# A change to a kernel

A Trainium2 kernel in raw Bass. Each change is traced through the code before it is run; then its result is given, and at the end why.

## The inputs

From the reference program:

~~~python
D_MODEL = 1024
BATCH = 1
SEQ = 512
DEPTH = 1
HEAD_DIM = 64
D_MIX = D_MODEL
RG_WIDTH = 3 * D_MIX // 8
HG_WIDTH = 3 * D_MIX // 8
SC_WIDTH = D_MIX - RG_WIDTH - HG_WIDTH
RG_HEADS = RG_WIDTH // HEAD_DIM
HG_HEADS = HG_WIDTH // HEAD_DIM
RG_CONV = 4
SC_CONV = 3
FFN_CONV = 3
RG_C = 8.0
HG_CHUNK = 64
D_FF = 2816
PLE_DIM = 256
EPS = 1e-6
PROJ_SIZES = [RG_WIDTH, RG_WIDTH,
              HG_WIDTH, HG_WIDTH, HG_WIDTH, HG_WIDTH,
              SC_WIDTH, SC_WIDTH, SC_WIDTH]
N_PROJ = sum(PROJ_SIZES)
PROJ_SPLITS = [int(s) for s in np.cumsum(PROJ_SIZES)[:-1]]
CHUNK = 64
Q_BLOCK = 128
NORM_EPS = 1e-6
MLA_HEADS = 8
MLA_Q_RANK = 384
MLA_KV_RANK = 256
MLA_NOPE = 64
MLA_ROPE = 32
MLA_QK_DIM = MLA_NOPE + MLA_ROPE
MLA_V = 64
ROPE_THETA = 10000.0
FOX_HEADS = 8
FOX_HEAD_DIM = 64
FOX_WIDTH = FOX_HEADS * FOX_HEAD_DIM
SSM_HEADS = 16
SSM_HEAD_DIM = 64
SSM_INNER = SSM_HEADS * SSM_HEAD_DIM
SSM_GROUPS = 2
SSM_STATE = 128
SSM_CONV = 4
N_BRANCH = 3
def setup_inputs(seed=0):
    out = dict(first_inputs(seed))
    for name, value in second_inputs(seed + 1).items():
        if name != "x":
            out[name + "_2"] = value
    return out
def setup_inputs(seed=0):
    import zlib
    import numpy as np
    out = dict(_drawn_inputs(seed))
    spreads = {}
    factors = {'rg_b_r': 8.0,
     'rg_b_i': 8.0,
     'mix_out_gain': 3.052,
     'norm_ffn_gain': 3.954,
     'norm_mix_g_2': 3.354,
     'b_gate_2': 8.0,
     'mla_q_norm_g_2': 8.0,
     'mla_kv_norm_g_2': 8.0,
     'mla_q_gain_2': 8.0,
     'mla_k_gain_2': 8.0,
     'fox_q_gain_2': 8.0,
     'fox_k_gain_2': 8.0,
     'ssm_conv_b_2': 22.966,
     'ssm_D_2': 200.0,
     'ssm_norm_g_2': 18.958,
     'norm_ffn_g_2': 12.221,
     'ffn_conv_b_2': 23.913}
    for name, (base, spread) in spreads.items():
        noise = np.random.default_rng([zlib.crc32(name.encode()), seed]).standard_normal(out[name].shape)
        drawn = base * np.exp(spread * noise) if base else spread * noise
        out[name] = __import__('jax').numpy.asarray(drawn.astype(out[name].dtype))
    for name, factor in factors.items():
        out[name] = (out[name] * factor).astype(out[name].dtype)
    return out
~~~

## The kernel

This version passes the check below. Parts that the changes do not touch are left out, as marked.

~~~python
from contextlib import ExitStack
import numpy as np
import concourse.bass as bass
from concourse import mybir
F32 = mybir.dt.float32
F32R = mybir.dt.float32r
I32 = mybir.dt.int32
ACT = mybir.ActivationFunctionType
ALU = mybir.AluOpType
AX = mybir.AxisListType.X
P = 128
S = 512
NT = S // P
D = 1024
KD = D // P
DFF = 2816
NF = DFF // P
EPS = 1e-6
HD = 64
# ... lines 20 to 25 stand in the diff
COL_KROPE = MLA_Q + MLA_KV
COL_FOX = COL_KROPE + ROPE
FOX = 512
COL_F = COL_FOX + 3 * FOX
COL_Z = COL_F + 8
SSM = 1024
# ... lines 32 to 86 left out
def counted(names):
    return {n: i + 1 for i, n in enumerate(names.split())}
SMALL_W = 80
SS_DVE = counted("v dl packed tok xdw0 h0 yt0 ysum0 y0 xdw1 h1 yt1 ysum1 y1")
SS_ACT = counted("raw e silu pexp dec bt0 bt1")
SS_PE = counted("tok turned0 states0 yoff0 yturned0 turned1 states1 yoff1 yturned1")
MP_ACT = counted("squares trig")
MP_DVE = counted("swaps angles krot")
MP_PE = counted("kswap")
TWO_PI = 2 * np.pi
TWO_PI_PARTS = [6.28125, 0.0019340515136718750, 1.255665914e-06]
PI_BELOW = 3.1415925
ROUNDING = 12582912.0
def inv_freq():
# ... lines 101 to 106 stand in the diff
NORM_N = dict(NORMS)
LO_BEFORE = {name: sum(n for m, n in NORMS[:i] if m != "final") for i, (name, _) in enumerate(NORMS)}
STREAMED = ("ffn1", "final", "ffn2")
SQ_BASE = {name: sum(n for m, n in NORMS[:i] if m not in STREAMED) for i, (name, _) in enumerate(NORMS)}
NORM_BASE = {name: sum(n for _, n in NORMS[:i]) for i, (name, _) in enumerate(NORMS)}
X_IN, X_WOUT1, X_DOWN1, X_PLE, X_WOUT2, X_DOWN2 = 0, 8, 16, 24, 32, 40
# ... lines 113 to 119 stand in the diff
    ctx = ExitStack()
    with ctx:
        def sem(name):
            return ctx.enter_context(nc.semaphore(name))
        base = -(-nc.sbuf_base // 64) * 64
# ... lines 125 to 132 left out
        WHI = fixed("WHI", [P, 2, WT], F32R)
        WLO = fixed("WLO", [P, 2, WT], F32R)
        HHI = fixed("HHI", [P, KD, S], F32R)
        HLO = fixed("HLO", [P, KD, S], F32R)
# ... lines 137 to 139 left out
        BONES = fixed("BONES", [P, P])
# ... lines 141 to 145 left out
        PRM = fixed("PRM", [P, 5 * P])
        EPSC = fixed("EPSC", [P, 1])
        CNEG = fixed("CNEG", [P, 2, RG])
        LOWB = fixed("LOWB", [P, 2, HG])
        SOFT = fixed("SOFT", [P, 4, RG])
# ... lines 151 to 155 left out
        R = fixed("R", [P, S])
# ... lines 157 to 163 left out
        Z = at("Z", 0, [P, N_PROJ, S])
        YP = at("YP", 48, [P, KD, S])
# ... lines 166 to 174 left out
        HQ = at("HQ", 71, [P, S])
        HK = at("HK", 73, [P, S])
        HG_ = at("HG_", 75, [P, S])
# ... lines 178 to 187 left out
        SQ1 = at("SQ1", 0, [P, KD, S])
# ... lines 189 to 260 left out
        x_acc, s_signs = sem("x_acc"), sem("s_signs")
        ss_dve, ss_act, ss_pe = sem("ss_dve"), sem("ss_act"), sem("ss_pe")
        s_rows, s_dec, s_spill, s_pos = sem("s_rows"), sem("s_dec"), sem("s_spill"), sem("s_pos")
        s_abc = [sem("s_abc0"), sem("s_abc1")]
        h_dfree, h_d, h_e, h_m, h_y = (sem(f"h_{x}") for x in "dfree d e m y".split())
        a_s, a_mx, a_exp, a_t, a_pt, a_pv, a_o = (sem(f"a_{x}") for x in "s mx exp t pt pv o".split())
        a_ready = sem("a_ready")
        s_frow = [sem("s_frow0"), sem("s_frow1")]
        q_sq, q_ms, q_r, q_done, v_out = (sem(x) for x in "q_sq q_ms q_r q_done v_out".split())
        o_t, o_hi, o_lo = sem("o_t"), sem("o_hi"), sem("o_lo")
        mp_act, mp_dve, mp_pe = sem("mp_act"), sem("mp_dve"), sem("mp_pe")
        mh_p, mh_sq, mh_free, mh_ms, mh_r, mh_qk, mh_v, mh_va = (sem(f"mh_{x}") for x in "p sq free ms r qk v va".split())
        g_sig, g_mid, g_sum, g_hi, g_lo = (sem(f"g_{x}") for x in "sig mid sum hi lo".split())
        s_oa = sem("s_oa")
        s_reload, s_fcols = sem("s_reload"), sem("s_fcols")
        PS = ctx.enter_context(nc.psum_tensor("PS", [P, 8, S], F32))
        s_raw = [sem("s_raw0"), sem("s_raw1")]
        s_hi, s_lo, s_started = sem("s_hi"), sem("s_lo"), sem("s_started")
        s_chunk, s_bank_free = sem("s_chunk"), sem("s_bank_free")
        n_sq, n_ms, n_r, n_h, n_hi, n_lo = (sem(f"n_{x}") for x in "sq ms r h hi lo".split())
        s_x, n_sum = sem("s_x"), sem("n_sum")
        s_const, s_mask, s_zeroed, s_params, s_pt, s_ptc, s_setup_a, s_setup_v = (
            sem(x) for x in "s_const s_mask s_zeroed s_params s_pt s_ptc s_setup_a s_setup_v".split())
        s_xin, s_xt, s_small = sem("s_xin"), sem("s_xt"), sem("s_small")
# ... lines 285 to 291 stand in the diff
        s_ot, s_oc, s_out = sem("s_ot"), sem("s_oc"), sem("s_out")
        def f32(t):
            return t.bitcast(F32)
        def wtile(tensor, slot, kts, cols, offset=0):
            return tensor[:, slot, offset:offset + kts * cols].rearrange("p (k n) -> p k n", n=cols)
        def rows(w):
# ... lines 298 to 300 left out
        def _(sp):
            def load(t, slot, kts, cols, src):
                if not isinstance(t, int) or t >= 2:
                    sp.wait_ge(s_lo, t - 1)
                half = kts // 2
                for k in (slice(0, half), slice(half, kts)):
# ... lines 307 to 313 left out
            def ffn(n):
# ... lines 315 to 321 left out
                with sp.Fori(0, 2) as i:
                    for half in range(2):
                        for part, (k0, kts) in enumerate(DOWN_PARTS):
                            j = 3 * half + part
                            col = sp.snap(i * 512 + half * 256)
# ... lines 327 to 511 left out
        def _(act):
            def hi_at(t):
# ... lines 514 to 516 left out
                act.activation(WHI[:, t % 2, :], WRAW[:, t % 2, :], ACT.Copy).then_inc(s_hi, 1)
            def hi_in_loop(i, per, t):
                act.wait_ge(s_raw[t % 2], i * (per // 2 * PER_LOAD) + PER_LOAD * (t // 2 + 1))
                act.wait_ge(s_started, i * per + t)
                act.activation(WHI[:, t % 2, :], WRAW[:, t % 2, :], ACT.Copy).then_inc(s_hi, 1)
            def norm(name, src, ready, scratch, width, to=None):
# ... lines 523 to 526 left out
                act.preload_act_table_set(LOG_EXP)
                for c in range(0 if name in STREAMED else n):
                    act.wait_ge(*ready(c))
                    act.activation(scratch[:, c, :], src(c), ACT.Square).then_inc(n_sq, 1)
                act.wait_ge(n_ms, use + 1)
                act.activation(LNT[:], PS[:, 4, :], ACT.Ln, bias=EPSC[:, 0:1], scale=1.0 / width)
                act.drain()
                act.activation(R[:], LNT[:], ACT.Exp, scale=-0.5).then_inc(n_r, 1)
                if to is not None:
                    for c in range(n):
                        act.wait_ge(n_h, first + c + 1)
                        act.activation(to[:, c, :], scratch[:, c, :], ACT.Copy).then_inc(n_hi, 1)
            def evacuate(name, to, func=ACT.Copy, part=None):
                t0, c0 = TILE0[name], CHUNK0[name]
                with act.Fori(*(part or (0, TILES[name] // 2))) as i:
                    for j in range(2):
                        hi_in_loop(i, 2, t0 + j + 1)
                        for m in range(2):
                            c = 2 * j + m
                            bank = (c0 + c) % 4
                            act.wait_ge(s_chunk, i * 4 + (c0 + c + 1))
                            act.activation(to[:, bass.ds(i * 4 + c, 1), :], PS[:, bank:bank + 1, :], func
                                           ).then_inc(s_bank_free, 1)
            def split_ahead(name, per):
                with act.Fori(0, TILES[name] // per) as i:
                    for j in range(per):
# ... lines 553 to 558 stand in the diff
                        act.wait_ge(s_chunk, i * 4 + (c0 + c + 1))
                        act.activation(acc, PS[:, (c0 + c) % 4, :], ACT.Identity,
                                       bias=PRM[:, bass.ds(chunk + bias, 1)] if n == 2 else 0.0,
                                       scale=PRM[:, bass.ds(chunk + tap, 1)]).then_inc(f_acc, 1)
                    hi_in_loop(i, 2, t0 + 1)
# ... lines 564 to 566 left out
                    for m in range(2):
                        act.wait_ge(f_tap, i * 4 + (2 * first + m + 1))
                        act.activation(FG[:, m, :], FG[:, m, :], ACT.Silu).then_inc(f_silu, 1)
                    for m in range(2):
                        newest(2 + m, FU[:, m, :], i * 2 + (NF + m))
                    for m in range(2):
                        act.wait_ge(f_prod, i * 2 + (first + m + 1))
                        act.activation(FHI[:, bass.ds(i * 2 + m, 1), :], FU[:, m:m + 1, :], ACT.Copy).then_inc(f_hi, 1)
# ... lines 575 to 583 left out
            norm("mix1", lambda c: X[:, c, :], lambda c: (s_x, X_IN + c + 1), NRM, D, HHI)
            act.activation(SOFT[:, 0, :], PRM[:, pc("rg_lambda"):pc("rg_lambda") + RG], ACT.Abs)
            act.drain()
            act.activation(SOFT[:, 0, :], SOFT[:, 0, :], ACT.Exp, scale=-1.0).then_inc(s_setup_a, 1)
            act.wait_ge(n_lo, KD)
            evacuate("proj1", Z, part=(0, 2))
            evacuate("proj1", Z, part=(2, 3))
            act.wait_ge(s_setup_v, 1)
            act.activation(LOWB[:, 0, :], LOWB[:, 1, :], ACT.Exp).then_inc(s_setup_a, 1)
            act.wait_ge(rg_pe, RG_PE["r_gate"])
            for c in range(RG):
                last = act.activation(RR[:, c, :], PS[:, 4 + c, :], ACT.Sigmoid,
                                      bias=PRM[:, pc("rg_b_r") + c:pc("rg_b_r") + c + 1])
            last.then_inc(rg_act, 1)
            evacuate("proj1", Z, part=(3, 4))
            act.wait_ge(rg_pe, RG_PE["i_gate"])
            for c in range(RG):
                last = act.activation(IG[:, c, :], PS[:, 4 + c, :], ACT.Sigmoid,
                                      bias=PRM[:, pc("rg_b_i") + c:pc("rg_b_i") + c + 1])
            last.then_inc(rg_act, 1)
            act.drain()
            for c in range(RG):
                act.activation(TH[:, c, :], RR[:, c, :], ACT.Tanh, scale=CNEG[:, 0, c:c + 1])
                act.activation(AD[:, c, :], RR[:, c, :], ACT.Exp, scale=CNEG[:, 0, c:c + 1])
                last = act.activation(Z[:, A_U + c, :], RR[:, c, :], ACT.Exp, scale=CNEG[:, 1, c:c + 1])
            last.then_inc(rg_act, 1)
            evacuate("proj1", Z, part=(4, 5))
            act.wait_ge(rg_dve, RG_DVE["b2"])
# ... lines 612 to 628 stand in the diff
                    dve(f"d{b}")
                    act.activation(HDD[:, b % 2, :], HDD[:, b % 2, :], ACT.Exp).then_inc(hg_act, 1)
                dve("dk")
                act.activation(HKD[:], HKD[:], ACT.Exp)
                act.activation(HQG[:], HG_[:], ACT.Exp)
                act.activation(HEGL[:], HG_[:, P - 1:S:P], ACT.Exp).then_inc(hg_act, 1)
                pe("turned")
                act.activation(HVT[:], PS[:, 0, :].rearrange("p (q n) -> p q n", n=P), ACT.Copy)
                act.activation(HKDT[:], PS[:, 1, :].rearrange("p (q n) -> p q n", n=P), ACT.Copy
# ... lines 638 to 657 stand in the diff
            for c in range(KD):
                act.wait_ge(s_x, X_DOWN1 + c + 1)
                act.activation(HHI[:, c, :], X[:, c, :], ACT.Copy).then_inc(e_hi, 1)
            act.wait_ge(e_pt, 1)
            act.activation(PHI[:], PS[:, 6:8, :], ACT.Copy).then_inc(e_phi, 1)
            t0, c0 = TILE0["pleproj"], CHUNK0["pleproj"]
            hi_at(t0 + 1)
            for c in range(KD):
                act.wait_ge(s_chunk, c0 + c + 1)
                act.activation(PP[:, c, :], PS[:, (c0 + c) % 4, :], ACT.Copy).then_inc(s_bank_free, 1)
            act.drain().then_inc(e_pp, 1)
            t0, c0 = TILE0["plegate"], CHUNK0["plegate"]
            for c in range(KD):
# ... lines 671 to 675 left out
                act.activation(PG[:, c % 2, :], PS[:, (c0 + c) % 4, :], ACT.Sigmoid).then_inc(s_bank_free, 1)
                act.drain().then_inc(e_g, 1)
            norm("final", lambda c: X[:, c, :], lambda c: (s_x, X_PLE + c + 1), NRM, D)
            norm("mix2", lambda c: X[:, c, :], lambda c: (n_h, NORM_BASE["mix2"]), NRM, D, HHI)
# ... lines 680 to 682 left out
            act.activation(SMC[0:SMALL_W, :], PS[0:SMALL_W, c % 4, :], ACT.Copy)
            act.activation(KROT[NOPE:QK, :], PS[0:ROPE, c % 4, :], ACT.Copy).then_inc(s_bank_free, 1)
# ... lines 685 to 688 left out
            act.activation(SMT[0:SMALL_W, 1, :], SMT[0:SMALL_W, 1, :], ACT.Exp, scale=-1.0)
            act.activation(SMB[64:80, 2:3], SMB[64:80, 2:3], ACT.Exp)
# ... lines 691 to 693 left out
            with act.Fori(0, 3) as i:
                for j in range(2):
                    hi_in_loop(i, 2, t0 + j + 1)
                    for m in range(2):
                        c = 2 * j + m
                        bank = (c0 + c) % 4
                        act.wait_ge(s_chunk, i * 4 + (c0 + c + 1))
                        act.activation(XBC[:, bass.ds(i * 4 + c, 1), :], PS[:, bank:bank + 1, :], ACT.Identity,
                                       bias=PRM[:, bass.ds(i * 4 + (b + c), 1)], scale=PRM[:, bass.ds(i * 4 + (w + c), 1)]
                                       ).then_inc(x_acc, 1)
            t0, c0 = TILE0["z"], CHUNK0["z"]
            for c in range(KD):
                if c % 2 == 0:
                    hi_at(t0 + c // 2 + 1)
                if c == 0:
                    act.wait_ge(s_bank_free, 4 + c0)
                    act.activation(XBC[:], XBC[:], ACT.Silu).then_inc(ss_act, 1)
# ... lines 711 to 716 left out
                act.activation(ZS[:, c, :], PS[:, (c0 + c) % 4, :], ACT.Silu).then_inc(s_bank_free, 1)
# ... lines 718 to 721 left out
            for g in range(2):
                act.wait_ge(ss_pe, SS_PE[f"turned{g}"])
                act.activation(BT[:], PS[:, 1, :].rearrange("p (q n) -> p q n", n=P), ACT.Copy).then_inc(ss_act, 1)
                with act.Fori(0, 4) as i:
                    for b in range(2):
                        act.wait_ge(h_d, i * 2 + (8 * g + b + 1))
                        act.activation(DM[:, b, :], DM[:, b, :], ACT.Exp).then_inc(h_e, 1)
            norm("ssm", lambda c: XBC[:, c, :], lambda c: (ss_dve, SS_DVE["y1"]), NS, SSM, YSHI)
            def attention(at):
                def out_of_bank(u):
# ... lines 732 to 735 left out
                    act.activation(PT[:, u % 2, 0:nk], PS[:, 4 + u % 2, 0:nk], ACT.Copy).then_inc(a_pt, 1)
# ... lines 737 to 747 left out
            def heads_out(hi, first):
                for c in range(4):
                    act.wait_ge(o_t, first + c + 1)
                    act.activation(hi[:, c, :], PS[:, 4 + c, :], ACT.Copy).then_inc(o_hi, 1)
                act.wait_ge(o_lo, first + 4)
            t0, c0 = TILE0["foxqk"], CHUNK0["foxqk"]
            with act.Fori(0, 2) as i:
                def root(c):
# ... lines 756 to 759 left out
                    act.activation(RF[:, c % 2, :], RF[:, c % 2, :], ACT.Exp, scale=-0.5).then_inc(q_r, 1)
                for j in range(2):
                    hi_in_loop(i, 2, t0 + j + 1)
                    for m in range(2):
                        c = 2 * j + m
                        bank = (c0 + c) % 4
# ... lines 766 to 768 left out
                        act.activation(SQF[:, c % 2, :], PS[:, bank, :], ACT.Square).then_inc(q_sq, 1)
# ... lines 770 to 788 left out
            for c in range(5):
# ... lines 790 to 792 left out
                act.activation(CR[:, c, :], PS[:, (c0 + c) % 4, :], ACT.Copy).then_inc(s_bank_free, 1)
# ... lines 794 to 797 left out
            for hh in range(2):
                act.activation(SQM[NOPE:QK, 2 * hh + 1, :], KROT[NOPE:QK, :], ACT.Square)
# ... lines 800 to 804 left out
            act.preload_act_table_set(LOG_EXP)
# ... lines 806 to 808 left out
            with act.Fori(0, 2) as i:
                for j in range(2):
                    def head(k):
                        return i * 4 + (2 * j + k)
                    def root(hh):
                        act.wait_ge(mh_ms, head(hh + 3))
                        act.wait_ge(mh_qk, head(hh + 2))
                        act.activation(RS2[0:QK, :, :], PS[0:QK, 4:6, :], ACT.Ln, bias=EPSC[0:QK, 0:1], scale=1.0 / QK)
                        act.drain()
                        act.activation(RS2[0:QK, :, :], RS2[0:QK, :, :], ACT.Exp, scale=-0.5).then_inc(mh_r, 1)
                    hi_in_loop(i, 2, t0 + j + 1)
                    for hh in range(2):
                        act.wait_ge(mh_p, head(hh + 1))
                        act.wait_ge(mh_ms, head(hh + 1))
                        act.activation(SQM[0:QK, 2 * hh, :], PS[0:QK, 2 * hh, :], ACT.Square)
                        act.activation(SQM[0:NOPE, 2 * hh + 1, :], PS[0:NOPE, 2 * hh + 1, :], ACT.Square).then_inc(mh_sq, 1)
                        act.wait_ge(mh_qk, head(hh + 1))
                        act.activation(QR[0:QK, hh, :], PS[0:QK, 2 * hh, :], ACT.Copy)
                        act.activation(KR[0:NOPE, hh, :], PS[0:NOPE, 2 * hh + 1, :], ACT.Copy).then_inc(mh_free, 1)
                    root(0)
                    act.wait_ge(mh_v, i * 2 + (j + 1))
                    act.activation(VA[:, :, bass.ds(i * 2 * P + j * P, P)], PS[:, 7, :].rearrange("p (q n) -> p q n", n=P),
                                   ACT.Copy).then_inc(mh_va, 1)
                    root(1)
# ... lines 833 to 838 stand in the diff
                    t, c, chunk = t0 + 5 * pair, c0 + 12 * pair, 2 * pair
                    act.wait_ge(g_lo, i * 4 + (chunk + 1))
                    def sigmoids(branch, to, first):
                        for m in range(2):
                            n = c + first + m
                            act.wait_ge(s_chunk, i * 24 + (n + 1))
                            act.activation(to[:, m, :], PS[:, n % 4, :], ACT.Sigmoid,
                                           bias=PRM[:, bass.ds(i * 4 + (gate + branch * KD + chunk + m), 1)]
# ... lines 847 to 857 left out
                    for m in range(2):
                        act.wait_ge(g_sum, i * 4 + (chunk + m + 1))
                        act.activation(MGHI[:, bass.ds(i * 4 + (chunk + m), 1), :], GA[:, m:m + 1, :], ACT.Copy
                                       ).then_inc(g_hi, 1)
            split_ahead("wout2", 2)
            norm("ffn2", lambda c: X[:, c, :], lambda c: (s_x, X_WOUT2 + c + 1), NRM, D, HHI)
            ffn(2)
            for n in range(1, 8, 2):
                act.wait_ge(s_ot, n + 1)
                act.activation(OTOK[:, n // 2, (n % 2) * S:(n % 2 + 1) * S], PS[:, n, :], ACT.Copy).then_inc(s_oa, 1)
        @block.vector
        def _(dve):
            def lo(t, slot):
# ... lines 871 to 873 left out
            def add_lo(to, a, hi_part):
                return dve.tensor_tensor(to, a, f32(hi_part), ALU.subtract)
            def stt(out, in0, scalar, in1, op0=ALU.mult, op1=ALU.mult):
                return dve.scalar_tensor_tensor(out=out, in0=in0, scalar=scalar, in1=in1, op0=op0, op1=op1)
            def norm(name, src, gain, scratch, hi_to=None, lo_to=None, out=None):
                use, n = NORM_USE[name], NORM_N[name]
                dve.wait_ge(n_r, use + 1)
                def low(c):
                    dve.wait_ge(n_hi, LO_BEFORE[name] + c + 1)
                    add_lo(lo_to[:, c, :], scratch[:, c, :], hi_to[:, c, :]).then_inc(n_lo, 1)
                for c in range(n):
                    to = scratch[:, c, :] if out is None else out(c)
                    stt(to, src(c), PRM[:, gain + c:gain + c + 1], R[:]).then_inc(n_h, 1)
# ... lines 887 to 895 left out
            def add_to_residual(name, loops, per, ends, last=False):
                t0, c0 = TILE0[name], CHUNK0[name]
                def body(i, offset=0, skip_last=False):
                    done = 0
                    for j in range(per):
                        if not (skip_last and j == per - 1):
                            lo(i * per + (t0 + j + 1), (t0 + j + 1) % 2)
                        if j in ends:
                            for _ in range(2):
                                bank = (c0 + done) % 4
                                xc = X[:, bass.ds(i * 4 + done, 1), :]
                                dve.wait_ge(s_chunk, i * 4 + (c0 + done + 1))
                                dve.tensor_tensor(xc, xc, PS[:, bank:bank + 1, :], ALU.add).then_inc(s_bank_free, 1)
# ... lines 909 to 914 left out
            def ffn(n):
                t0, c0, first = TILE0[f"up{n}"], CHUNK0[f"up{n}"], (n - 1) * NF
                with dve.Fori(0, NF // 2) as i:
                    def taps(c, acc, chunk):
                        bank = (c0 + c) % 4
# ... lines 920 to 923 left out
                        stt(acc[:, 2:], PS[:, bank, 0:S - 2], PRM[:, bass.ds(chunk + FFN_TAP[n][0], 1)], acc[:, 2:],
                            op1=ALU.add).then_inc(s_bank_free, 1)
# ... lines 926 to 967 left out
            dve.wait_ge(s_bank_free, 4 + CHUNK0["proj1"] + 2 * RG)
# ... lines 969 to 995 left out
            dve.tensor_tensor(SOFT[:, 0, :], SOFT[:, 0, :], SOFT[:, 2, :], ALU.add)
# ... lines 997 to 999 left out
            low = PRM[:, pc("hg_lower_bounds"):pc("hg_lower_bounds") + HG]
            dve.tensor_tensor(LOWB[:, 1, :], low, low, ALU.subtract)
# ... lines 1002 to 1004 left out
            dve.reciprocal(SOFT[:, 1, :], LOWB[:, 0, :])
            dve.drain()
            dve.tensor_tensor(SOFT[:, 1, :], SOFT[:, 1, :], LOWB[:, 0, :], ALU.mult)
            dve.drain()
            dve.tensor_tensor(LOWB[:, 0, :], SOFT[:, 1, :], SOFT[:, 1, :], ALU.subtract)
            dve.drain()
            dve.tensor_scalar(LOWB[:, 1, :], LOWB[:, 0, :], -1.0, 1.0, ALU.mult, ALU.add)
            lo_only("proj1", 2, (3, 5))
            dve.wait_ge(rg_act, RG_ACT["exps"])
            stt(TH[:], Z[:, A_U:A_U + RG, :], 1.0, TH[:], op0=ALU.add)
# ... lines 1015 to 1021 left out
            for c in range(RG):
                dve.tensor_tensor_scan(U[:, c, :], AD[:, c, :], IG[:, c, :], 0.0, ALU.mult, ALU.add)
            dve.drain().then_inc(rg_dve, 1)
            dve.wait_ge(s_bank_free, 4 + CHUNK0["wout1"])
            cv, acc = Z[:, C_C:C_C + SC, :], Z[:, C_V:C_V + SC, :]
# ... lines 1027 to 1029 left out
            for c in range(SC):
                dve.tensor_scalar(acc[:, c, :], cv[:, c, :], PRM[:, w + 2 * SC + c:w + 2 * SC + c + 1], None, ALU.mult)
            for back in (1, 2):
                dve.drain()
                k = w + (2 - back) * SC
                for c in range(SC):
                    stt(acc[:, c, back:], cv[:, c, 0:S - back], PRM[:, k + c:k + c + 1], acc[:, c, back:], op1=ALU.add)
            dve.drain()
            dve.tensor_tensor(YP[:, RG + HG:KD, :], acc, Z[:, C_B:C_B + SC, :], ALU.mult)
# ... lines 1039 to 1044 stand in the diff
                def act(name):
                    dve.wait_ge(hg_act, i * len(HG_ACT) + HG_ACT[name])
                def pe(name):
                    dve.wait_ge(hg_pe, i * len(HG_PE) + HG_PE[name])
                def halves(t, b):
                    v = t.rearrange("p (n two h) -> p n two h", two=2, h=2 ** b)
                    return v[:, :, 0, :], v[:, :, 1, :]
                def level_exponents(b):
                    even, odd = halves(HG_[:], b)
# ... lines 1054 to 1058 left out
                def level_product(b):
# ... lines 1060 to 1065 left out
                    dve.tensor_tensor(m_odd, e_odd, halves(HQ[:], b)[1], ALU.mult)
                    dve.drain().then_inc(hg_dve, 1)
                def take(level):
                    for h in range(2):
                        dve.copy_predicated(
                            out=HST[:, h, :].rearrange("p (q n) -> p q n", n=P),
# ... lines 1072 to 1081 stand in the diff
                act("logf")
                dve.tensor_tensor_scan(HG_[:], RESET[:], HG_[:], 0.0, ALU.mult, ALU.add)
                dve.drain()
                for b in range(LEVELS + 1):
                    if b < LEVELS:
# ... lines 1087 to 1092 left out
                gv = HG_[:].rearrange("p (q n) -> p q n", n=P)
# ... lines 1094 to 1097 left out
                act("decays")
                pe(f"g{LEVELS}")
                dve.tensor_tensor(HKD[:], HKD[:], HK[:], ALU.mult)
                dve.tensor_tensor(HQG[:], HQG[:], HQ[:], ALU.mult)
# ... lines 1102 to 1104 left out
                for q in range(3):
                    for h in range(2):
                        b = slice(h * HD, (h + 1) * HD)
                        new = PS[b, 2, q * P + h * HD:q * P + (h + 1) * HD]
                        if q == 0:
                            dve.tensor_copy(HS[b, q, b], new)
                        else:
# ... lines 1112 to 1131 stand in the diff
            for c in range(KD):
                dve.wait_ge(e_hi, c + 1)
                add_lo(HLO[:, c, :], X[:, c, :], HHI[:, c, :]).then_inc(e_lo, 1)
            dve.wait_ge(e_phi, 1)
            add_lo(PLO[:], PS[:, 6:8, :], PHI[:]).then_inc(e_plo, 1)
            t0 = TILE0["plegate"]
            lo(t0, t0 % 2)
            dve.wait_ge(e_pp, 1)
            for c in range(KD):
                t = t0 + c // 2 + 1
                if c % 2 == 0:
                    lo(t, t % 2)
# ... lines 1144 to 1146 left out
                dve.tensor_tensor(X[:, c, :], X[:, c, :], PG[:, c % 2, :], ALU.add)
                dve.drain().then_inc(s_x, 1)
            norm("final", lambda c: X[:, c, :], pc("final_norm_gain"), NRM, out=lambda c: X[:, c, :])
            norm("mix2", lambda c: X[:, c, :], pc("norm_mix_g_2"), NRM, HHI, HLO)
            dve.drain().then_inc(h_dfree, 2)
            small, decay_rows = slice(0, SMALL_W), slice(64, 80)
            t = TILE0["small"]
            lo(t + 1, (t + 1) % 2)
# ... lines 1155 to 1157 left out
            dve.tensor_scalar(SMT[small, 0, :], SMC[small, :], SMB[small, 0:1], SMB[small, 1:2], ALU.add, ALU.mult)
            dve.drain().then_inc(ss_dve, 1)
            t0, c0, w = TILE0["xbc"], CHUNK0["xbc"], pc("ssm_conv_w_2")
            with dve.Fori(0, 3) as i:
                for j in range(2):
                    lo(i * 2 + (t0 + j + 1), (t0 + j + 1) % 2)
                    for m in range(2):
                        c = 2 * j + m
                        dve.wait_ge(x_acc, i * 4 + (c + 1))
                        for back in (1, 2, 3):
                            acc = XBC[:, bass.ds(i * 4 + c, 1), back:]
                            bank = (c0 + c) % 4
                            last = stt(acc, PS[:, bank:bank + 1, 0:S - back],
                                       PRM[:, bass.ds(i * 4 + (w + (3 - back) * NXBC + c), 1)], acc, op1=ALU.add)
# ... lines 1172 to 1175 left out
            lo(t0 + 1, (t0 + 1) % 2)
# ... lines 1177 to 1281 left out
            def heads_out(hi, lo_to, first):
                for c in range(4):
                    dve.wait_ge(o_hi, first + c + 1)
                    add_lo(lo_to[:, c, :], PS[:, 4 + c, :], hi[:, c, :]).then_inc(o_lo, 1)
# ... lines 1286 to 1312 left out
            half, rope = ROPE // 2, slice(NOPE, QK)
# ... lines 1314 to 1402 left out
        def _(pe):
            def mm(out, lhsT, rhs, start=True, stop=True):
                return pe.matmul(out, lhsT, rhs, start=start, stop=stop)
# ... lines 1406 to 1415 left out
            def weights(slot, kts, cols, m, offset=0, width=P):
                hi, lo = (wtile(t, slot, kts, cols, offset) for t in (WHI, WLO))
# ... lines 1418 to 1431 left out
            def down(name):
                t0, c0 = TILE0[name], CHUNK0[name]
                with pe.Fori(0, 2) as i:
                    for half in range(2):
                        for part, (k0, kts) in enumerate(DOWN_PARTS):
                            j = 3 * half + part
                            pe.wait_ge(s_lo, i * 6 + (t0 + j + 1))
                            for m in range(2):
                                c = 2 * half + m
# ... lines 1441 to 1447 left out
            def norm(name, scratch):
# ... lines 1449 to 1451 left out
                if name in STREAMED:
                    pe.wait_ge(n_sum, STREAMED.index(name) + 1)
                    last = mm(PS[:, 4, :], ONES[:], R[:])
                else:
                    for c in range(n):
                        pe.wait_ge(n_sq, first + c + 1)
                        last = mm(PS[:, 4, :], ONES[:], scratch[:, c, :], start=c == 0, stop=c == n - 1)
# ... lines 1459 to 1474 left out
            columns("proj1", (HHI, HLO), "mix1", (0, 3))
            pe.wait_ge(s_small, SMALL_LOADS)
            pe.wait_ge(rg_dve, RG_DVE["u"])
            for c in range(RG):
                last = mm(PS[:, 4 + c, :], WR[:, c, :], YP[:, c, :])
            last.then_inc(rg_pe, 1)
            columns("proj1", (HHI, HLO), part=(3, 4))
            pe.wait_ge(rg_act, RG_ACT["r_sigmoid"])
            for c in range(RG):
                last = mm(PS[:, 4 + c, :], WI[:, c, :], YP[:, c, :])
            last.then_inc(rg_pe, 1)
# ... lines 1486 to 1491 stand in the diff
                def dve(name):
                    pe.wait_ge(hg_dve, i * len(HG_DVE) + HG_DVE[name])
                for level in range(LEVELS + 1):
                    dve("qk" if level == 0 else f"m{level - 1}")
                    if level >= 2:
                        dve(f"c{level - 2}")
                    for h in range(2):
                        for q in range(NT):
                            b, cols = slice(h * HD, (h + 1) * HD), slice(q * P, (q + 1) * P)
                            keys = HK[b, cols] if level == 0 else HM[b, (level - 1) % 2, cols]
                            queries = HQ[b, cols] if level == 0 else HM[b, (level - 1) % 2, cols]
                            last = mm(PS[:, 4 + 2 * (level % 2) + h, cols], keys, queries)
                    last.then_inc(hg_pe, 1)
                dve("gated")
                for q in range(NT):
                    cols = slice(q * P, (q + 1) * P)
# ... lines 1508 to 1510 left out
                act("v_turned")
                for q in range(3):
                    last = mm(PS[:, 2, q * P:(q + 1) * P], HKDT[:, q, :], HVT[:, q, :])
                last.then_inc(hg_pe, 1)
                dve("state")
                for q in range(NT):
                    cols = slice(q * P, (q + 1) * P)
                    if q:
                        mm(PS[:, 3, cols], HS[:, q - 1, :], HQG[:, cols], stop=False)
                    for h in range(2):
# ... lines 1521 to 1533 stand in the diff
            columns("up1", (HHI, HLO), "ffn1")
            pe.wait_ge(f_lo, NF)
            down("down1")
            pe.wait_ge(e_p, 16 * NT)
            for k in range(PLE // P):
# ... lines 1539 to 1549 left out
            columns("plegate", (HHI, HLO))
# ... lines 1551 to 1555 left out
            exact(PS[0:SMALL_W, c % 4, :], *weights(t % 2, KD, SMALL_W, 0, width=SMALL_W), *moving(HHI, HLO), KD,
                  opening=True, ready=LO_BEFORE["mix2"]).then_inc(s_chunk, 1)
            columns("xbc", (HHI, HLO))
            columns("z", (HHI, HLO))
# ... lines 1560 to 1562 left out
            for q in range(NT):
                cols = slice(q * P, (q + 1) * P)
# ... lines 1565 to 1567 left out
            for g in range(2):
                if g:
                    pe.wait_ge(ss_dve, SS_DVE["y0"])
                for q in range(NT):
                    cols = slice(q * P, (q + 1) * P)
# ... lines 1573 to 1575 left out
                    last = mm(PS[:, 2, cols], XBC[:, 8 + g, cols], XBC[:, 10 + g, cols])
# ... lines 1577 to 1636 left out
            with pe.Fori(0, 2) as i:
                def sums(c):
# ... lines 1639 to 1641 left out
                    mm(PS[:, 4 + c % 2, :], BONES[:], SQF[:, c % 2, :]).then_inc(q_ms, 1)
# ... lines 1643 to 1685 left out
            mm(PS[rope, 6, :], SW[rope, 1, :], KROT[rope, :]).then_inc(mp_pe, 1)
# ... lines 1687 to 1692 left out
            with pe.Fori(0, 2) as i:
                for j in range(2):
# ... lines 1695 to 1697 left out
                    def sums(hh):
# ... lines 1699 to 1704 left out
                        mm(PS[rope, 6, :], SW[rope, 0, :], QR[rope, hh, :]).then_inc(mh_ms, 1)
# ... lines 1706 to 1772 left out
~~~

## The check

Each version is built for the chip and then run in the instruction-level simulator with its race detector on. The run must end, and the outputs must be finite and agree with the reference within bounds. A version can fail by a data race, a semaphore race, a deadlock, NaN or inf, wrong values, a read of memory that it has not written, or a refusal by the build. The simulator fills memory that was never written with NaN and refuses most reads of bytes that still belong to an earlier tile.

## Change 1, to the kernel above

~~~diff
--- before.py
+++ after.py
@@ -20,6 +20,7 @@
 RG, HG, SC = 3, 3, 2
 A_U, A_GATE, B_Q, B_F, B_V, B_G, C_B, C_C, C_V = 0, 3, 6, 9, 12, 15, 18, 20, 22
 N_PROJ = 24
+EARLY = (0, 1, 2, 6, 7)
 PLE = 256
 MLA_Q, MLA_KV, ROPE = 384, 256, 32
 NOPE, QK = 64, 96
@@ -101,6 +102,8 @@
     inv = (1.0 / (np.float32(10000.0) ** (np.arange(0, ROPE, 2, dtype=np.float32) / np.float32(ROPE)))).astype(np.float32)
     return np.ascontiguousarray(np.concatenate([inv, inv])[:, None])
 LOG_EXP = "natural_log_exp_and_others"
+SILU = "silu_and_others"
+SIGMOID = "sigmoid_and_others"
 SMALL_LOADS = 16 * 16
 NORMS = [("mix1", 8), ("ffn1", 8), ("final", 8), ("mix2", 8), ("ssm", 8), ("mlaq", 3), ("mlakv", 2), ("ffn2", 8)]
 NORM_USE = {name: i for i, (name, _) in enumerate(NORMS)}
@@ -113,7 +116,7 @@
 RG_DVE = counted("u b2 recurrence gated")
 RG_ACT = counted("r_sigmoid sigmoids exps beta gelus")
 RG_PE = counted("r_gate i_gate")
-HG_ACT = counted("q_sigmoid logf e0 e1 e2 e3 e4 e5 e6 decays v_turned out")
+HG_ACT = counted("v logf e0 e1 e2 e3 e4 e5 e6 decays v_turned out")
 HG_DVE = counted("qk d0 d1 m0 d2 m1 c0 d3 m2 c1 d4 m3 c2 d5 m4 c3 d6 m5 c4 m6 c5 dk c6 gated c7 state")
 HG_PE = counted("g0 g1 g2 g3 g4 g5 g6 g7 turned states out")
 def build(nc, dram, out):
@@ -285,7 +288,7 @@
         rg_dve, rg_act, rg_pe = sem("rg_dve"), sem("rg_act"), sem("rg_pe")
         sc_done = sem("sc_done")
         hg_act, hg_dve, hg_pe = sem("hg_act"), sem("hg_dve"), sem("hg_pe")
-        hn_sq, hn_ps, hn_r, hn_g, hn_y, hn_hi, hn_lo = (sem(f"hn_{x}") for x in "sq ps r g y hi lo".split())
+        hn_sq, hn_ps, hn_l, hn_r, hn_g, hn_y, hn_hi, hn_lo = (sem(f"hn_{x}") for x in "sq ps l r g y hi lo".split())
         f_acc, f_tap, f_silu, f_prod, f_hi, f_lo = (sem(f"f_{x}") for x in "acc tap silu prod hi lo".split())
         e_hi, e_lo, e_p, e_pt, e_phi, e_plo, e_pp, e_g = (
             sem(f"e_{x}") for x in "hi lo p pt phi plo pp g".split())
@@ -553,6 +556,7 @@
                         hi_in_loop(i, per, TILE0[name] + j + 1)
             def ffn(n):
                 t0, c0, tap, first = TILE0[f"up{n}"], CHUNK0[f"up{n}"], FFN_TAP[n][2], (n - 1) * NF
+                act.preload_act_table_set(SILU)
                 bias = pc("ffn_conv_b_2")
                 with act.Fori(0, NF // 2) as i:
                     def newest(c, acc, chunk):
@@ -612,17 +616,26 @@
             act.activation(TH[:], TH[:], ACT.Sqrt, scale=-1.0).then_inc(rg_act, 1)
             act.activation(Z[:, A_GATE:A_GATE + RG, :], Z[:, A_GATE:A_GATE + RG, :], ACT.Gelu_apprx_tanh
                            ).then_inc(rg_act, 1)
+            act.activation(Z[:, B_F:B_F + HG, :], Z[:, B_F:B_F + HG, :], ACT.Sigmoid)
+            act.activation(Z[:, B_Q:B_Q + HG, :], Z[:, B_Q:B_Q + HG, :], ACT.Silu)
+            act.activation(Z[:, B_G:B_G + HG, :], Z[:, B_G:B_G + HG, :], ACT.Silu).then_inc(hn_g, 1)
             evacuate("proj1", Z, part=(5, 6))
+            act.preload_act_table_set(LOG_EXP)
+            act.wait_ge(sc_done, 1)
             act.wait_ge(rg_dve, RG_DVE["gated"])
+            for k, c in enumerate(EARLY):
+                act.activation(Z[:, C_B + k, :], YP[:, c, :], ACT.Square).then_inc(hn_sq, 1)
+            act.wait_ge(hn_ps, 1)
+            act.activation(Z[:, C_B:C_B + 4, :], PS[:, 4:8, :], ACT.Ln, bias=EPSC[:, 0:1], scale=1.0 / HD)
+            act.activation(Z[:, C_B + 4, :], PS[:, 0, :], ACT.Ln, bias=EPSC[:, 0:1], scale=1.0 / HD).then_inc(hn_l, 1)
+            act.drain()
+            act.activation(Z[:, C_B:C_B + 5, :], Z[:, C_B:C_B + 5, :], ACT.Exp, scale=-0.5).then_inc(hn_r, 1)
             with act.Fori(0, HG) as i:
                 def dve(name):
                     act.wait_ge(hg_dve, i * len(HG_DVE) + HG_DVE[name])
                 def pe(name):
                     act.wait_ge(hg_pe, i * len(HG_PE) + HG_PE[name])
-                act.activation(HG_[:], Z[:, bass.ds(i + B_F, 1), :], ACT.Sigmoid)
-                act.activation(HQ[:], Z[:, bass.ds(i + B_Q, 1), :], ACT.Silu)
                 act.activation(HVS[:], Z[:, bass.ds(i + B_V, 1), :], ACT.Copy).then_inc(hg_act, 1)
-                act.preload_act_table_set(LOG_EXP)
                 dve("qk")
                 act.activation(HG_[:], HG_[:], ACT.Ln).then_inc(hg_act, 1)
                 for b in range(LEVELS):
@@ -638,20 +651,20 @@
                                ).then_inc(hg_act, 1)
                 pe("out")
                 act.activation(YP[:, bass.ds(i + RG, 1), :], PS[:, 3:4, :], ACT.Copy).then_inc(hg_act, 1)
-            act.activation(Z[:, B_G:B_G + HG, :], Z[:, B_G:B_G + HG, :], ACT.Silu).then_inc(hn_g, 1)
-            act.preload_act_table_set(LOG_EXP)
-            act.wait_ge(sc_done, 1)
             act.drain()
-            act.activation(SQ1[:], YP[:], ACT.Square).then_inc(hn_sq, 1)
-            for half in range(2):
-                four = slice(4 * half, 4 * half + 4)
-                act.wait_ge(hn_ps, half + 1)
-                act.activation(SQ1[:, four, :], PS[:, 4:8, :], ACT.Ln, bias=EPSC[:, 0:1], scale=1.0 / HD)
-                act.drain()
-                act.activation(SQ1[:, four, :], SQ1[:, four, :], ACT.Exp, scale=-0.5).then_inc(hn_r, 1)
-            for c in range(KD):
-                act.wait_ge(hn_y, c + 1)
-                act.activation(HHI[:, c, :], YP[:, c, :], ACT.Copy).then_inc(hn_hi, 1)
+            for c in range(RG, RG + HG):
+                act.activation(SQ1[:, c, :], YP[:, c, :], ACT.Square).then_inc(hn_sq, 1)
+            def hi_of(order):
+                for k in order:
+                    c = (EARLY + (3, 4, 5))[k]
+                    act.wait_ge(hn_y, k + 1)
+                    act.activation(HHI[:, c, :], YP[:, c, :], ACT.Copy).then_inc(hn_hi, 1)
+            hi_of((0, 1))
+            act.wait_ge(hn_ps, 2)
+            act.activation(SQ1[:, RG:RG + HG, :], PS[:, 4:7, :], ACT.Ln, bias=EPSC[:, 0:1], scale=1.0 / HD)
+            act.drain()
+            act.activation(SQ1[:, RG:RG + HG, :], SQ1[:, RG:RG + HG, :], ACT.Exp, scale=-0.5).then_inc(hn_r, 1)
+            hi_of(range(2, KD))
             split_ahead("wout1", 2)
             norm("ffn1", lambda c: X[:, c, :], lambda c: (s_x, X_WOUT1 + c + 1), NRM, D, HHI)
             ffn(1)
@@ -833,6 +846,7 @@
             with act.Fori(0, 4) as i:
                 attention(lambda k: i * 8 + (k + 32))
             heads_out(YMHI, 4)
+            act.preload_act_table_set(SIGMOID)
             t0, c0, gate = TILE0["merge"], CHUNK0["merge"], pc("b_gate_2")
             with act.Fori(0, 2) as i:
                 for pair in range(2):
@@ -1039,6 +1053,7 @@
             dve.drain().then_inc(sc_done, 1)
             dve.wait_ge(rg_act, RG_ACT["gelus"])
             dve.tensor_tensor(U, U, Z[:, A_GATE:A_GATE + RG, :], ALU.mult)
+            dve.wait_ge(hn_g, 1)
             dve.memset(HS[:], 0.0)
             dve.drain().then_inc(rg_dve, 1)
             with dve.Fori(0, HG) as i:
@@ -1072,10 +1087,10 @@
                             mask=HMASK[:, level, :].unsqueeze(1).broadcast_to([P, NT, P]),
                             data=PS[:, 4 + 2 * (level % 2) + h, :].rearrange("p (q n) -> p q n", n=P))
                     dve.drain().then_inc(hg_dve, 1)
-                act("q_sigmoid")
+                act("v")
                 dve.memset(HST[:], 0.0)
-                dve.tensor_scalar(HQ[:], HQ[:], HD ** -0.5, None, ALU.mult)
-                dve.tensor_scalar(HG_[:], HG_[:], LOWB[:, 1, bass.ds(i, 1)], LOWB[:, 0, bass.ds(i, 1)], ALU.mult, ALU.add)
+                dve.tensor_scalar(HQ[:].unsqueeze(1), Z[:, bass.ds(i + B_Q, 1), :], HD ** -0.5, None, ALU.mult)
+                dve.tensor_scalar(HG_[:].unsqueeze(1), Z[:, bass.ds(i + B_F, 1), :], LOWB[:, 1, bass.ds(i, 1)], LOWB[:, 0, bass.ds(i, 1)], ALU.mult, ALU.add)
                 dve.drain()
                 dve.tensor_scalar(HK[:], HG_[:], -1.0, 1.0, ALU.mult, ALU.add)
                 dve.drain().then_inc(hg_dve, 1)
@@ -1112,20 +1127,22 @@
                             stt(HS[b, q, b], HS[b, q - 1, b], HEGL[b, q:q + 1], new, op1=ALU.add)
                     dve.drain()
                 dve.drain().then_inc(hg_dve, 1)
-            for c in range(KD):
-                dve.wait_ge(hn_r, c // 4 + 1)
+            order = EARLY + (3, 4, 5)
+            for k, c in enumerate(order):
+                early = k < len(EARLY)
+                dve.wait_ge(hn_r, 1 if early else 2)
                 g = pc("mix_out_gain") + c
-                stt(YP[:, c, :], YP[:, c, :], PRM[:, g:g + 1], SQ1[:, c, :])
-                if RG <= c < RG + HG:
-                    dve.wait_ge(hn_g, 1)
+                stt(YP[:, c, :], YP[:, c, :], PRM[:, g:g + 1], Z[:, C_B + k, :] if early else SQ1[:, c, :])
+                if not early:
                     dve.drain()
                     dve.tensor_tensor(YP[:, c, :], YP[:, c, :], Z[:, B_G + c - RG, :], ALU.mult)
                 dve.drain().then_inc(hn_y, 1)
-                if c:
-                    dve.wait_ge(hn_hi, c)
-                    add_lo(HLO[:, c - 1, :], YP[:, c - 1, :], HHI[:, c - 1, :])
+                if k:
+                    done = order[k - 1]
+                    dve.wait_ge(hn_hi, k)
+                    add_lo(HLO[:, done, :], YP[:, done, :], HHI[:, done, :])
             dve.wait_ge(hn_hi, KD)
-            add_lo(HLO[:, KD - 1, :], YP[:, KD - 1, :], HHI[:, KD - 1, :]).then_inc(hn_lo, 1)
+            add_lo(HLO[:, order[-1], :], YP[:, order[-1], :], HHI[:, order[-1], :]).then_inc(hn_lo, 1)
             add_to_residual("wout1", 2, 2, (0, 1))
             norm("ffn1", lambda c: X[:, c, :], pc("norm_ffn_gain"), NRM, HHI, HLO)
             ffn(1)
@@ -1486,6 +1503,11 @@
             columns("proj1", (HHI, HLO), part=(4, 6))
             pe.wait_ge(rg_act, RG_ACT["sigmoids"])
             pe.wait_ge(s_bank_free, 4 + CHUNK0["wout1"])
+            for k, bank in enumerate((4, 5, 6, 7, 0)):
+                pe.wait_ge(hn_sq, k + 1)
+                last = mm(PS[:, bank, :], BONES[:], Z[:, C_B + k, :])
+            last.then_inc(hn_ps, 1)
+            pe.wait_ge(hn_l, 1)
             with pe.Fori(0, HG) as i:
                 def act(name):
                     pe.wait_ge(hg_act, i * len(HG_ACT) + HG_ACT[name])
@@ -1521,13 +1543,10 @@
                         b = slice(h * HD, (h + 1) * HD)
                         last = mm(PS[b, 3, cols], HVT[:, q, b], HST[:, h, cols], start=q == 0)
                 last.then_inc(hg_pe, 1)
-            for half in range(2):
-                pe.wait_ge(hn_sq, 1)
-                if half:
-                    pe.wait_ge(hn_r, 1)
-                for c in range(4):
-                    last = mm(PS[:, 4 + c, :], BONES[:], SQ1[:, 4 * half + c, :])
-                last.then_inc(hn_ps, 1)
+            for k in range(HG):
+                pe.wait_ge(hn_sq, len(EARLY) + k + 1)
+                last = mm(PS[:, 4 + k, :], BONES[:], SQ1[:, RG + k, :])
+            last.then_inc(hn_ps, 1)
             pe.wait_ge(hn_lo, 1)
             columns("wout1", (HHI, HLO))
             norm("ffn1", NRM)
~~~

### Trace

**Step 1, the hunks in order.**
- `EARLY = (0, 1, 2, 6, 7)` is new, and so are two table-set names.
- `HG_ACT`: its first name `q_sigmoid` becomes `v`.
- A semaphore `hn_l` is added.
- ACT `ffn` and the merge each get a table preload.
- ACT before the HG loop: Sigmoid and two Silus on Z chunks 6-11 and 15-17, `hn_g` moved up; waits on `sc_done` and `gated`; five squares into Z 18-22; Ln from banks 4-7 and 0; Exp.
- ACT in the loop: Sigmoid, Silu and preload go.
- ACT after the loop: three squares into `SQ1[:, 3:6]`, `hi_of`.
- DVE: `hn_g` wait before `gated`; HQ and HG_ read from Z; the tail runs in the order 0,1,2,6,7,3,4,5.
- PE: five sums before the loop, three after it.

**Step 2, the early Sigmoid and Silu inputs.** Who writes Z 6-11 and 15-17, and is a same-engine read behind the write? ACT `evacuate` writes four chunks a trip: trip 1 gives 4-7, trip 2 gives 8-11, trip 3 gives 12-15, trip 4 gives 16-19. The printed `act.drain()` after the second sigmoids covers trips 0-3. Chunks 16 and 17 come after that drain, and no drain stands between them and the Silu on `B_G`. Does anything order them? In trip 4 ACT copies 16 and 17 (j=0), then issues `hi_in_loop` for the j=1 tile, which raises `s_hi`. DVE's `lo_only("proj1", 2, (3, 5))` comes before its `exps` wait, and `b2` comes later. Its body is left out, but its trips 3 and 4 split the low parts of those tiles, which need WHI. ACT then does `act.wait_ge(rg_dve, RG_DVE["b2"])` before Sqrt. The Trainium skill (ScalarE queue) states strict FIFO, so 16 and 17 are complete when that later increment arrives. Sqrt and Gelu over 1536 columns, plus Sigmoid and Silu, also stand between, but the order does not rest on them. The order holds on the printed lines.

**Step 3, scratch in Z 18-22.** Last users: `evacuate(part=(5, 6))` writes 20-23 and trip 4 writes 18-19; DVE reads C_B, C_C, C_V for the short convolution and ends with `dve.drain().then_inc(sc_done, 1)`. ACT waits `sc_done` 1 before the first square. Squares read YP 0-2 (the gated product, `rg_dve` "gated" after a drain) and YP 6-7 (written before `sc_done`). Both sources are closed. YP 3-5 is not touched here.

**Step 4, early sums on PE.** Banks 4,5,6,7,0 with k=0..4. Earlier users of 4-6 were read by the sigmoids, awaited by `RG_ACT["sigmoids"]`. Bank 0 is awaited by `s_bank_free >= 4 + CHUNK0["wout1"]`. Each matmul waits `hn_sq >= k+1`. The increment of `hn_ps` sits on the last matmul, and matmuls complete in program order. Ln `PS[:, 4:8]` fills Z 18-21 and `PS[:, 0]` fills 22, so slot k matches EARLY[k]: 3 to chunk 6, 4 to chunk 7. `hn_l` rises on the second Ln, behind the first on the FIFO. PE waits `hn_l` 1 before level 0 writes banks 4 and 5. No collision is left. The Exp in place follows a drain and raises `hn_r` to 1.

**Step 5, a cycle before the loop?** PE waits for squares, ACT for `gated` and `sc_done`. DVE's `gated` now needs `hn_g` 1, which ACT raises before `evacuate(part=(5, 6))`; DVE's convolution needs that evacuation, and ACT reaches it with nothing pending on DVE beyond what was there before. PE's `columns(part=(4, 6))` precedes the new waits. The chain runs forward: evacuation, convolution, `gated`, squares, sums, Ln, loop.

**Step 6, the HG loop.** ACT increments `hg_act` per trip: HVS 1, Ln 1, exponents 7, decays 1, v_turned 1, out 1, in total 12, equal to the length of the list. Trip 0: `act("v")` is 1; DVE writes HQ from Z 6 and HG_ from Z 9, both shaped [P,1,S] on each side. Trip 2: `v` is 25, Z 8 and Z 11. Can DVE overwrite HQ or HG_ while trip i-1 still reads them? PE's last reads precede `pe("out")`, which ACT awaits before the out copy and the next HVS copy; ACT's own reads of HG_ are earlier on its queue. `act("v")` therefore covers both. ACT's Ln waits `qk`, raised after DVE's drain. Silu and Sigmoid values are behind `hn_g`. The scale and the affine are the former arithmetic.

**Step 7, do loop buffers overlap Z 18-22?** Offsets show Z at 0 with 24 chunks of 2 KiB, ending at 48, YP at 48 to 64, HQ, HK and HG_ at 71, 73 and 75. The printed HG buffers lie above Z. The places of HM, HDD, HST and the rest are left out, so nothing is concluded from them.

**Step 8, late squares.** ACT drains after the loop, then squares YP 3-5 into `SQ1[:, 3:6]`, bytes of Z 3-5 (A_GATE), last read by DVE before `gated`. `hn_sq` reaches 6, 7, 8, the values PE awaits. Banks 4-6: the last readers are DVE's c6 and c7, before `state`, which PE awaited. `hn_ps` 2, Ln, drain, Exp, `hn_r` 2.

**Step 9, the tail by hand.** DVE k=0: `hn_r` 1, product, `hn_y` 1. k=1: `hn_y` 2, awaits `hn_hi` 1, low part of chunk 0. k=2: `hn_y` 3, awaits `hn_hi` 2. k=3: awaits `hn_hi` 3, which ACT gives only after `hn_ps` 2 and the late Exp; neither needs DVE. k=5: `hn_r` 2 is already due; drain, gate with Z 15, `hn_y` 6. k=7: `hn_y` 8, awaits `hn_hi` 7, low part of order[6]=4. Finally `hn_hi` 8, chunk 5, `hn_lo`. Gains use the true chunk c. `hi_of((0, 1))` and `hi_of(range(2, KD))` use the same order, so each count names one chunk. HHI was last read by proj1's matmuls, all complete by then.

**Step 10, tables.** The loop uses Copy, Ln and Exp under LOG_EXP, preloaded before it. The Trainium skill names `sigmoid_and_others`; it does not name `silu_and_others`, so a refused name is a residual risk. Copy and identity are filler in every set.

**Step 11, weighing.** No fault was found. The riskiest new access is the overwriting of Z 18-22 before and across the loop, closed against its old readers by `act.wait_ge(sc_done, 1)`; unseen overlays and the set name remain. The forecast is a pass.

Verdict before the run: it passes the check (chance of passing: 86 in 100).

### Result

The version passed the check.

## Why change 1 passed

A near version failed with a data race:

~~~text
RaceCondition: Single-core race (core 0)
WRITE(HST_92) without proper synchronization with prior op READ(HST_92) which is PE instruction #708, but this WRITE is only synchronized with PE instructions through #707.
Prior Instruction I-6144 :  PE Matmult wait:S[hg_dve]>=R[PE_tmp_6141] out=[dt.float32@PS_set+1536:[[4096, 64], [1, 128]]] in=[dt.float32@HST_92_set:[[1024, 128], [1, 128]], dt.float32@HVT_93_set:[[512, 128], [1, 64]]] start_tensor_calc=True stop_tensor_calc=True tile_size=(128, 64) tile_position=(0, 0) 
Current Instruction I-3318 : DVE Memset out=[dt.float32@HST_92_set:[[1024, 128], [1, 1024]]] mode=Const constant=0 
~~~

From that version to this one:

~~~diff
--- before.py
+++ after.py
@@ -1088,4 +1088,5 @@
                             data=PS[:, 4 + 2 * (level % 2) + h, :].rearrange("p (q n) -> p q n", n=P))
                     dve.drain().then_inc(hg_dve, 1)
+                act("v")
                 dve.memset(HST[:], 0.0)
                 dve.tensor_scalar(HQ[:].unsqueeze(1), Z[:, bass.ds(i + B_Q, 1), :], HD ** -0.5, None, ALU.mult)
~~~

The place most likely to break is the top of the DVE head loop: `dve.memset(HST[:], 0.0)` refills a buffer that PE read in the previous trip, in `mm(PS[b, 3, cols], HVT[:, q, b], HST[:, h, cols], start=q == 0)`.

`act("v")` keeps it right. In trip i it waits for `hg_act` at i*12+1. ACT raises that with its `HVS` copy, after the earlier trip's `pe("out")` wait and `YP` copy. `pe("out")` counts the `hg_pe` increment on the last output matmul, and the TensorE page says matmuls complete in program order. So all `HST` reads finish before the memset.

The near version differs by that one wait. Its message names this pair: DVE Memset I-3318 writes HST_92 while PE Matmult #708 (I-6144), reading HST_92 and writing PS+1536 (bank 3), is covered only through #707. Which earlier DVE wait reaches #707 is not printed; likely one on the states matmuls. The near version was without the wait that `act("q_sigmoid")` gave the original kernel.

The deciding rule, that a write must be ordered after another engine's earlier read, comes from the message; the ordering itself comes from the code. The simulator pass settles nothing about the chip.

The trace in hindsight. The forecast was right. Step 6 decided it: it ran `hg_act` as 12 per trip (1+1+7+1+1+1), gave 25 for trip 2, and tied `act("v")` to the earlier trip's `pe("out")`. It applied this to HQ and HG_ and did not name HST, the buffer that the near version broke on; the same wait covers it. Step 11 put the greatest risk at Z 18-22 instead.

Steps 2 and 7 rested partly on left-out lines: the body of `lo_only` and the places of HM, HDD and HST. Steps 2 and 4 take completion order from the strict FIFO of ScalarE. The pass settles step 10's doubt about `silu_and_others` for the build, and step 7's overlay doubt as far as the simulator's checks reach.

To carry over. When producer work is moved out of a loop, list every buffer that the first instructions after its old wait overwrite, and check that some remaining wait still covers the previous trip's readers on other engines; here one wait on a `v` count guards `HST` as well as `HQ` and `HG_`.
